# A change to a kernel

A Trainium2 kernel in raw Bass. Each change is traced through the code before it is run; then its result is given, and at the end why.

## The inputs

From the reference program:

~~~python
D_MODEL = 1024
BATCH = 1
SEQ = 512
DEPTH = 1
GRID_W = 64
CTX_LEN = 256
EPS = 1e-6
NA_HEADS = 8
HEAD_DIM = 64
NA_WIDTH = NA_HEADS * HEAD_DIM
NA_ROWS = 8
NA_COLS = 16
ROPE_THETA = 10000.0
SSD_HEADS = 8
SSD_HEAD_DIM = 64
SSD_WIDTH = SSD_HEADS * SSD_HEAD_DIM
SSD_GROUPS = 2
SSD_STATE = 128
SSD_CONV = 3
SSD_CHUNK = 128
GN = SSD_GROUPS * SSD_STATE
XBC_WIDTH = SSD_WIDTH + 2 * GN
MIX_WIDTH = NA_WIDTH + SSD_WIDTH
IN_WIDTH = 3 * NA_WIDTH + SSD_WIDTH + XBC_WIDTH + 2 * SSD_HEADS
D_FF = 2816
FFN_CONV = 3
N_MIXERS = 2
ATT_Q_HEADS = 16
ATT_KV_HEADS = 4
ATT_GROUP = ATT_Q_HEADS // ATT_KV_HEADS
ATT_HEAD_DIM = 64
WINDOW = 128
ATT_BLOCK = 128
REL_BUCKETS = 32
REL_MAX_DIST = 128
RET_HEADS = 4
RET_QK_DIM = D_MODEL // RET_HEADS
RET_V_DIM = 2 * RET_QK_DIM
RET_CHUNK = 128
ROPE_BASE = 10000.0
FFN_HIDDEN = -(-8 * D_MODEL // (3 * 256)) * 256
_drawn_inputs = setup_inputs
def setup_inputs(seed=0):
    out = dict(first_inputs(seed))
    for name, value in second_inputs(seed + 1).items():
        if name != "x":
            out[name + "_2"] = value
    return out
def setup_inputs(seed=0):
    import zlib
    import numpy as np
    out = dict(_drawn_inputs(seed))
    spreads = {}
    factors = {'ctx': 17.372,
     'rpb': 7.085,
     'ssd_conv_b': 8.0,
     'ssd_d': 8.0,
     'ffn_conv_b': 8.0,
     'att_sink_2': 8.0,
     'mix_norm_pre_2': 4.493,
     'mix_norm_post_2': 3.291,
     'ffn_norm_pre_2': 3.019,
     'ffn_norm_post_2': 4.415,
     'c_ctx': 5.075}
    for name, (base, spread) in spreads.items():
        noise = np.random.default_rng([zlib.crc32(name.encode()), seed]).standard_normal(out[name].shape)
        drawn = base * np.exp(spread * noise) if base else spread * noise
        out[name] = __import__('jax').numpy.asarray(drawn.astype(out[name].dtype))
    for name, factor in factors.items():
        out[name] = (out[name] * factor).astype(out[name].dtype)
    return out
~~~

## The kernel

This version passes the check below. Parts that the changes do not touch are left out, as marked.

~~~python
from contextlib import ExitStack
import concourse.bass as bass
import numpy as np
from concourse import mybir
ALU = mybir.AluOpType
ACT = mybir.ActivationFunctionType
F32 = mybir.dt.float32
F32R = mybir.dt.float32r
AX_X = mybir.AxisListType.X
P = 128
D = 1024
DC = D // P
S = 512
CTX = 256
ROWS = 8
# ... lines 16 to 21 left out
QH = 16
BUCKETS, MAX_DIST, WINDOW = 32, 128, 128
NEG = -1e30
BLK = 2048
# ... lines 26 to 32 stand in the diff
KEY_COL = [0, 8, 24, 32]
VARIANT = [0, 1, 1, 2]
VAR_AT = [16, 8, 0]
WT = 48
# ... lines 37 to 50 left out
A_KT, A_KCT, A_X, A_XST, A_BT, A_CT, A_COS, A_SIN, A_TMP = 10752, 12800, 13824, 17920, 19968, 20992, 22016, 22528, 23040
# ... lines 52 to 72 left out
def build(nc, T):
    es = ExitStack()
    with es:
# ... lines 76 to 79 left out
        ps = [es.enter_context(nc.psum_tensor(f"bank{i}", [P, 512], F32)) for i in range(8)]
# ... lines 81 to 93 left out
        with nc.sbuf_tensor("arena", [P, ARENA], F32) as arena:
# ... lines 95 to 122 left out
        neg_max, row_sum, row_inv, sink_e = (view(small, 192 + 16 * k, 16) for k in range(4))
        neg_a = small[:, 368:384]
        neg_sink, sink_in, ctx_top = view(small, 256, 16), view(small, 272, 16), view(small, 288, 16)
# ... lines 126 to 134 left out
        hi_done, lo_done = sem("hi_done"), sem("lo_done")
        half_used = sem("half_used")
        tile_free = sem("tile_free")
# ... lines 138 to 141 left out
        dve_ch = sem("dve_chain")
# ... lines 143 to 145 left out
        tap_done, tap_silu = sem("tap_done"), sem("tap_silu")
# ... lines 147 to 150 left out
        bias_in, bias2_in = sem("bias_in"), sem("bias2_in")
# ... lines 152 to 159 left out
        at1 = {n: sem(f"att1_{n}") for n in ("zero", "scores", "top", "nmax", "probs", "rinv", "norm", "ptr", "pt", "pv", "ohi", "olo")}
        at2 = {n: sem(f"att2_{n}") for n in ("zero", "scores", "nmax", "probs", "sinkin", "sinke", "rinv", "norm",
                                              "ptr", "pt_act", "pt_dve", "pv", "ohi", "olo")}
        sd = {n: sem(f"ssd_{n}") for n in ("tr", "tok", "cs", "col", "wend", "xw", "st", "stf", "cb", "cbf", "bc",
# ... lines 164 to 168 left out
        X, XR, HC = A(A_X, DC, S), A(A_XR, DC, S), A(A_HCTX, DC, CTX)
        row1, row2 = A(A_ROW1, 1024), A(A_ROW2, 1024)
        HID = A(A_HID, FC, S)
        q1, kT, kcT, vcT = view4(arena, A_QT, 4, 2, S), A(A_KT, 4, S), A(A_KCT, 4, CTX), A(A_VCT, 4, CTX)
# ... lines 173 to 175 left out
        cosT, sinT, tmp = A(A_COS, S), A(A_SIN, S), A(A_TMP, 4, 512)
# ... lines 177 to 183 left out
        def high_aside(act, b):
            act.wait_ge(raw_in[b % 2], 16 * (b // 2 + 1))
            nc.scalar.activation(aside[b][0], w_raw[b % 2][:], ACT.Copy).then_inc(hi_done, 1)
        def low_aside(pool, b):
# ... lines 188 to 191 left out
            last.then_inc(lo_done, 1)
# ... lines 193 to 196 left out
        def load_block(sp, b, off=0):
            if b >= 2 or not isinstance(off, int):
                sp.wait_ge(lo_done, (b - 1) + off)
            src = T["w"][bass.ds(b + off, 1)].rearrange("a p n -> p (a n)")
            sp.dma_start(w_raw[b % 2][:], src).then_inc(raw_in[b % 2], 16)
        def high(act, b, off=0, used=None):
# ... lines 203 to 205 left out
            nc.scalar.activation(w_hi[b % 2][:], w_raw[b % 2][:], ACT.Copy).then_inc(hi_done, 1)
        def low(pool, b, off=0, used=None):
# ... lines 208 to 213 left out
            last.then_inc(lo_done, 1)
        def chunk_products(b, ft, bank, k, first=0, final=DC - 1):
            hi, lo = (w[b % 2][:, :].rearrange("p (f k n) -> p f k n", f=2, k=DC) for w in (w_hi, w_lo))
            for m, (w, x) in enumerate(((hi, h_hi), (hi, h_lo), (lo, h_hi))):
                last = nc.tensor.matmul(bank[:, :], w[:, ft, k, :], x[:, k, :], start=k == first and m == 0, stop=k == final and m == 2)
            return last
        def products(pe, b, ft, bank, off=0):
            if ft == 0:
                pe.wait_ge(lo_done, b + 1 + off)
# ... lines 223 to 225 left out
        def lead(pe, b, h_from, between=None):
            pe.wait_ge(lo_done, b + 1)
# ... lines 228 to 235 left out
            pe.wait_ge(lo_done, b + 2)
# ... lines 237 to 240 left out
        def down_products(pe, b, off, gslot, bank_free=None):
            pe.wait_ge(lo_done, b + 1 + off)
# ... lines 243 to 257 left out
            pe.wait_ge(tile_free, bank_free)
# ... lines 259 to 285 left out
        def squares(act, r, c, src, buf, n=S, scale=1.0):
# ... lines 287 to 289 left out
            nc.scalar.activation(buf[:, k % 2, 0:n], src, ACT.Square, scale=scale).then_inc(sq_done, 1)
# ... lines 291 to 319 left out
        def sqrt_table():
            nc.scalar.activation(warm, con_("eps"), ACT.Sqrt)
        def root(act, r, bank, n=S, eps="eps"):
            act.wait_ge(mean_done, r + 1)
            nc.scalar.activation(rcol[r], ps[bank][:, 0:n // P], ACT.Sqrt, bias=con_(eps)).then_inc(root_done, 1)
# ... lines 325 to 327 left out
        def spread(pe, r, bank, n=S, of=None):
            if of is None:
                pe.wait_ge(scale_done, r + 1)
            col = rcol[r] if of is None else of
# ... lines 332 to 334 left out
        def affine(act, m, gain, shift, xn, hb, aside=None, turned=None):
            for c in range(DC):
# ... lines 337 to 339 left out
                nc.scalar.activation(h_hi[:, c, :], src, ACT.Identity, bias=shift(c), scale=gain(c))
                if k >= 2:
                    act.wait_ge(h_low, k - 1)
                nc.scalar.activation(hb[:, c % 2, :], src, ACT.Identity, bias=shift(c),
                                     scale=gain(c)).then_inc(aff_done, 1)
# ... lines 345 to 365 left out
        y_part, y_inverse, y_mean = small[:, 336:344], small[:, 344:348], small[:, 348:352]
# ... lines 367 to 370 left out
        def tokens(v, c0, w):
            return v.rearrange("p (r c) -> p r c", r=ROWS)[:, :, c0:c0 + w]
# ... lines 373 to 385 left out
            TR.append(([v[:, f, at:at + 128] for v, at in src for f in range(2)],
                       btok[:, c:c + 2, :].rearrange("p a b -> p (a b)")))
        N_TR = len(TR)
# ... lines 389 to 395 stand in the diff
            def scores(G, odd):
                j, t, u = G // 4, G % 4, 2 * G + odd
# ... lines 398 to 412 stand in the diff
                last.then_inc(s["ptr"], 1)
            def weigh(G):
                j, t = G // 4, G % 4
                pe.wait_ge(s["pt"], 2 * G + 2)
                if G:
                    pe.wait_ge(s["olo"], 2 * G)
                pair = slice(j * 128, (j + 1) * 128)
                for kb in range(4):
                    v = vkey[:, 2 * t + kb, pair] if kb < 2 else vctx[:, kb - 2, pair]
                    last = nc.tensor.matmul(ps[7][:, 0:256], v, pt1[G % 2][:, kb, :],
                                            start=kb == 0, stop=kb == 3)
                last.then_inc(s["pv"], 1)
            for G in turns:
                if G < NG:
                    scores(G, 0)
                    scores(G, 1)
                if G >= 2:
                    weigh(G - 2)
                if 1 <= G <= NG:
                    turn(G - 1, 0)
                    turn(G - 1, 1)
        def out1(G, odd):
            j, t = G // 4, G % 4
            rows, at = slice(64 * odd, 64 * odd + 64), 128 * odd
            hi, lo = (h[rows, j:j + 1, :].rearrange("p a (r t c) -> p (a t) r c", r=ROWS, t=4)[:, t] for h in (h_hi, h_lo))
            return hi, lo, ps[7][rows, at:at + 128].rearrange("p (r c) -> p r c", r=ROWS)
        def attention1_act(act, turns):
            s = at1
            def exp(G, odd):
                u = 2 * G + odd
# ... lines 443 to 455 stand in the diff
                                     ps[TURN1[u % 4]][:, :].rearrange("p (k q) -> p k q", k=4), ACT.Copy).then_inc(s["pt"], 1)
            def out_high(G):
                act.wait_ge(s["pv"], G + 1)
                for odd in range(2):
                    hi, lo, src = out1(G, odd)
                    nc.scalar.activation(hi, src, ACT.Copy).then_inc(s["ohi"], 1)
            for G in turns:
                if G < NG:
                    exp(G, 0)
                if G >= 2:
                    out_high(G - 2)
                if G < NG:
                    exp(G, 1)
                if 1 <= G <= NG:
                    copy(G - 1, 0)
                    copy(G - 1, 1)
        def attention1_dve(dve, turns):
# ... lines 473 to 483 stand in the diff
                                               accum_out=neg_max[:, col]).then_inc(s["nmax"], 1)
            def inverse(G):
                two = slice(2 * G % 16, 2 * G % 16 + 2)
# ... lines 487 to 493 left out
            for G in turns:
                if 1 <= G <= NG:
                    inverse(G - 1)
                if G < NG:
                    top(G, 0)
                    top(G, 1)
                if G >= 2:
                    out_low(G - 2)
                if G in (5, 7, 9, 11):
                    q = (G - 5) // 2
                    if q == 0:
                        dve.wait_ge(hi_done, B_OUT + 2)
                    part = slice(q * 512, q * 512 + 512)
                    last = nc.vector.tensor_tensor(w_lo[1][:, part], w_raw[1][:, part], w_hi[1][:, part], ALU.subtract)
                    if q == 3:
                        last.then_inc(lo_done, 1)
        def attention1_pool(pool):
            s = at1
            for u in range(2 * NG):
                pool.wait_ge(s["rinv"], u // 2 + 1)
                nc.gpsimd.tensor_scalar(prob1[u % 4], prob1[u % 4], row_inv[:, u % 16:u % 16 + 1], 1.0,
                                        ALU.mult, ALU.mult).then_inc(s["norm"], 1)
        NG = 16
# ... lines 517 to 525 left out
        def attention2_pe(pe):
            s = at2
            def scores(G, hq):
# ... lines 529 to 532 left out
                nc.tensor.matmul(ps[u % 3][:, 0:128 * (hi - lo)], q2[:, 2 * g + hq // 2, t * 128:(t + 1) * 128],
                                 k2[:, g, hq % 2, lo * 128:hi * 128], start=True, stop=True).then_inc(s["scores"], 1)
# ... lines 535 to 569 left out
        def attention2_act(act):
# ... lines 571 to 580 left out
            def copy(G, hq):
# ... lines 582 to 587 left out
                nc.scalar.activation(pt2[:, G % 2, 0:n, hq * 128:(hq + 1) * 128],
                                     ps[3 + hq][:, 0:128 * n].rearrange("p (k q) -> p k q", k=n), ACT.Copy).then_inc(s["pt_act"], 1)
            def out_high(G):
                g, t, lo, hi = span2(G)
                act.wait_ge(s["pv"], G + 1)
                for odd in range(2):
                    nc.scalar.activation(h_hi[64 * odd:64 * odd + 64, 2 * g:2 * g + 2, t * 128:(t + 1) * 128],
                                         heads2(ps[7], odd), ACT.Copy).then_inc(s["ohi"], 1)
            for G in range(NG + 2):
# ... lines 597 to 609 left out
                if G < NG:
                    exp(G, 3)
                    act.wait_ge(s["sinkin"], G + 1)
                    nc.scalar.activation(sink_e[:, four], sink_in[:, four], ACT.Exp).then_inc(s["sinke"], 1)
        def attention2_dve(dve, link):
# ... lines 615 to 617 left out
            def top(G, hq):
                g, t, lo, hi = span2(G)
                u, w, off = 4 * G + hq, 128 * (hi - lo), (1 - (t - lo)) * 128
                dve.wait_ge(s["scores"], u + 1)
                h = 4 * g + hq
                nc.vector.tensor_tensor_reduce(out=ps[u % 3][:, 0:w], in0=ps[u % 3][:, 0:w], in1=b2[:, h, off:off + w], scale=-1.0,
                                               scalar=neg_sink[:, h:h + 1], op0=ALU.add, op1=ALU.min,
                                               accum_out=neg_max[:, u % 16:u % 16 + 1]).then_inc(s["nmax"], 1)
# ... lines 626 to 635 left out
            def out_low(G):
                g, t, lo, hi = span2(G)
                for odd in range(2):
                    dve.wait_ge(s["ohi"], 2 * G + odd + 1)
                    to = (slice(64 * odd, 64 * odd + 64), slice(2 * g, 2 * g + 2), slice(t * 128, (t + 1) * 128))
                    nc.vector.tensor_tensor(h_lo[to], heads2(ps[7], odd), h_hi[to], ALU.subtract).then_inc(s["olo"], 1)
# ... lines 642 to 692 left out
        def ssd_pool():
            pool = nc.gpsimd
            pool.wait_ge(at1["pv"], NG)
# ... lines 696 to 717 left out
        def ssd_pe(pe):
            pe.wait_ge(at1["olo"], 2 * NG)
# ... lines 720 to 728 left out
            def sums(c):
                if c:
                    pe.wait_ge(sd["cb"], 2 * c)
                for g in range(2):
                    last = nc.tensor.matmul(ps[0][:, g * 128:(g + 1) * 128], chunk_of(bT, c)[:, g], chunk_of(cT, c)[:, g],
                                            start=True, stop=True)
                last.then_inc(sd["cb"], 1)
                for d in range(2):
                    n = 2 * c + d
                    if n >= 2:
                        pe.wait_ge(sd["dmin"], n - 1)
                    for h in range(HEADS):
                        col = dtok[:, c, 16 + 8 * d + h:17 + 8 * d + h]
                        last = nc.tensor.matmul(ps[1 + 2 * d + h // 4][:, (h % 4) * 128:(h % 4 + 1) * 128],
                                                col.to_broadcast([P, P]), tri[d], start=True, stop=True)
                    last.then_inc(sd["bc"], 1)
            def outputs(c):
                pe.wait_ge(sd["m"], 2 * c + 2)
                pe.wait_ge(sd["cbf"], 2 * c + 2)
                if c >= 2:
                    pe.wait_ge(sd["yf"], c - 1)
                for h in range(HEADS):
                    hp, hh = h // 2, h % 2
                    out = ps[5 + c % 2][64 * hh:64 * hh + 64, hp * 128:(hp + 1) * 128]
                    cols = slice(h * 64, h * 64 + 64)
                    for d in range(2):
                        u = 2 * (c % 2) + d
                        nc.tensor.matmul(out, hin[:, 4 * d + c, cols], c_exp[u][:, h, :], start=d == 0, stop=False)
                        last = nc.tensor.matmul(out, x_dt[u][:, cols], decay[u][:, h, :], start=False, stop=d == 1)
                last.then_inc(sd["y"], 1)
            def y_mean(c):
                pe.wait_ge(sd["sq"], c + 1)
                for f in range(4):
                    last = nc.tensor.matmul(ps[7][:, c:c + 1], y_sq[:, f, :], con_("mean512")[:, 0:1], start=f == 0, stop=f == 3)
# ... lines 763 to 776 stand in the diff
                last = nc.tensor.matmul(ps[7][:, t * P:(t + 1) * P], y_root[:, t:t + 1].to_broadcast([P, P]), ident, start=True, stop=True)
            last.then_inc(sd["root"], 1)
        def ssd_act(act):
            for n in range(9):
                if n < 8:
# ... lines 782 to 785 left out
                    for half in range(2):
                        last = nc.scalar.activation(ex[d][:, 4 * half:4 * half + 4, :].rearrange("p a b -> p (a b)"),
                                                    ps[1 + 2 * d + half][:, :], ACT.Exp)
                    last.then_inc(sd["e"], 1)
                if n:
                    act.wait_ge(sd["dmin"], n)
# ... lines 792 to 797 stand in the diff
            nc.scalar.activation(y_root, ps[7][:, 0:4], ACT.Sqrt, bias=con_("eps")).then_inc(sd["root"], 1)
            for hp in range(4):
                act.wait_ge(sd["yn"], hp + 1)
                nc.scalar.activation(h_hi[:, 4 + hp, :], xsT[:, hp, :], ACT.Copy).then_inc(sd["hi"], 1)
# ... lines 802 to 806 left out
        def ssd_dve(dve, link):
# ... lines 808 to 821 left out
            def exponents(n):
                c, d = n // 2, n % 2
                if d == 0:
                    dve.wait_ge(sd["cb"], 2 * c + 1)
# ... lines 826 to 831 left out
                    last.then_inc(sd["cb"], 1)
# ... lines 833 to 835 left out
                for half in range(2):
                    col = cscol[:, d, c * 8 + 4 * half:c * 8 + 4 * half + 4].unsqueeze(2).to_broadcast([P, 4, 128])
                    last = nc.vector.tensor_tensor(decay[n % 4][:, 4 * half:4 * half + 4, :],
                                                   ps[1 + 2 * d + half][:, :].rearrange("p (h i) -> p h i", h=4), col, ALU.subtract)
                link(last)
                nc.vector.tensor_scalar(decay[n % 4], decay[n % 4], 0.0, None, ALU.min).then_inc(sd["dmin"], 1)
            def factors(n):
                c, d = n // 2, n % 2
                dve.wait_ge(sd["dexp"], n + 1)
                cb = cbm[c % 2][:, 2 * d:2 * d + 2, :].unsqueeze(2).to_broadcast([P, 2, 4, 128])
                nc.vector.tensor_tensor(groups(decay[n % 4]), groups(decay[n % 4]), cb, ALU.mult).then_inc(sd["cbf"], 1)
# ... lines 847 to 877 left out
        def _(sp):
            sp.dma_start(par[:], T["par"]).then_inc(par_in, 16)
            for k in range(8):
# ... lines 881 to 888 left out
                if k == 5:
                    sp.dma_start(HC, T["ctx"].rearrange("p (c n) -> p c n", c=DC)).then_inc(ctx_in, 16)
            load_block(sp, 0)
            load_block(sp, 1)
# ... lines 893 to 895 left out
            sp.wait_ge(h_low, 8)
            sp.dma_start(arena[0:32, A_CON2:A_CON2 + 1024], T["con2"]).then_inc(con2_in, 16)
            load_block(sp, 2)
# ... lines 899 to 915 stand in the diff
                for u in range(2):
                    load_block(sp, B_UP + u, 2 * i)
                    load_ada(sp, T["ada2"][bass.ds(u + 2 * i, 1)].rearrange("a p n -> p (a n)"), 24 + u, 2 * i)
            for u in range(2):
                load_block(sp, B_DOWN + u)
            for u in range(2):
                load_block(sp, B_DOWN + 2 + u)
            for u in range(2):
                load_ada(sp, T["ada2"][22 + u], 46 + u)
            with sp.Fori(0, 4) as i:
                for u in range(2):
                    load_block(sp, B_DOWN + 4 + u, 2 * i)
            load_block(sp, 50)
# ... lines 929 to 933 left out
            with sp.Fori(0, 3) as i:
                for u in range(2):
                    load_block(sp, 51 + u, 2 * i)
            load_block(sp, 57)
            load_block(sp, 58)
            with sp.Fori(0, 16) as i:
                for u in range(2):
                    load_block(sp, 59 + u, 2 * i)
            load_block(sp, 91)
# ... lines 943 to 949 left out
        def _(pool):
# ... lines 951 to 960 left out
            lows(8, B_OUT - 8)
            low(pool, B_OUT)
# ... lines 963 to 1003 left out
        def _(pe):
# ... lines 1005 to 1036 left out
            def w_in_tile(n, off=0, ctx=True):
                pe.wait_ge(tile_free, n - 3 + off)
                if ctx:
                    if n % 2 == 0:
                        pe.wait_ge(lo_done, n // 2 + 1 + off // 2)
                    ctx_product(n, off)
                products(pe, n // 2, n % 2, ps[n % 4], off // 2)
            pe.wait_ge(lo_done, 1)
            for k in range(DC - 1):
                pe.wait_ge(h_low, k + 1)
                for ft in (0, 1):
                    chunk_products(0, ft, ps[ft], k)
            pe.wait_ge(row1_out, 2)
            pe.wait_ge(lo_done, 2)
            for ft in (0, 1):
                for k in range(DC - 1):
                    chunk_products(1, ft, ps[2 + ft], k)
# ... lines 1054 to 1056 left out
            for ft in (0, 1):
                chunk_products(0, ft, ps[ft], DC - 1).then_inc(half_used, 1)
            for ft in (0, 1):
                ctx_product(2 + ft)
                chunk_products(1, ft, ps[2 + ft], DC - 1).then_inc(half_used, 1)
            pe.wait_ge(con2_in, 16)
            nc.tensor.matmul(ps[7][0:16, :], par_("relb", 32), onehot, start=True, stop=True).then_inc(brow_done, 1)
            def turn_group(k):
                if k >= 2:
                    pe.wait_ge(tr_out, k - 1)
                if k == 0:
                    pe.wait_ge(tile_free, 8)
# ... lines 1069 to 1078 left out
            def dt_products():
                pe.wait_ge(wdt_ready, 1)
                pe.wait_ge(tr_out, 12)
                for k in range(DC):
                    col = slice(16 * k, 16 * k + 16)
                    for m, (w, x) in enumerate(((wdt_hi, h_hi), (wdt_hi, h_lo), (wdt_lo, h_hi))):
                        nc.tensor.matmul(ps[6][0:16, :], w[:, col], x[:, k, :], start=k == 0 and m == 0, stop=k == DC - 1 and m == 2)
# ... lines 1086 to 1092 left out
                    last = nc.tensor.transpose(ps[4][:, 16 * c:16 * c + 16], dtraw[:, c * 128:(c + 1) * 128], ident[0:16, 0:16])
                last.then_inc(sd["tr"], 1)
            def dt_sums():
                pe.wait_ge(sd["tok"], 1)
# ... lines 1097 to 1103 stand in the diff
                if n == 15:
# ... lines 1105 to 1120 stand in the diff
                    for n in range(4):
                        pe.wait_ge(tile_free, f0 + n - 3 + 4 * i)
                        products(pe, b0 + n // 2, n % 2, ps[n], 2 * i)
            def last_turn(b, f):
                for n in (0, 1):
                    pe.wait_ge(tile_free, f + n - 3)
                    products(pe, b, n, ps[n])
                pe.wait_ge(tile_free, f)
                pe.wait_ge(lo_done, b + 2)
                for k in range(4):
                    for ft in (0, 1):
                        last = chunk_products(b + 1, ft, ps[2 + ft], k)
                last.then_inc(low_chunks_read, 1)
                for ft in (0, 1):
# ... lines 1135 to 1144 stand in the diff
                for t in (0, 1):
                    pe.wait_ge(g_split, g0 + t + 1)
                    down_products(pe, b0 + t, 0, t, bank_free if t == 0 else None)
# ... lines 1148 to 1153 left out
                pe.wait_ge(lo_done, b0 + 8)
                for k in (4, 5, 6, 7, 2, 3, 0, 1):
                    if k in (2, 0):
                        pe.wait_ge(g_split, g0 + (10 if k == 2 else 11))
                    for ft in (0, 1):
                        last = chunk_products(b0 + 7, ft, ps[ft], k, None, 1)
                        if k == 1:
                            last.then_inc(half_used, 1)
                for f in range(2, DC):
                    b = b0 + 7 + f // 2
                    if f % 2 == 0:
                        pe.wait_ge(lo_done, b + 1)
                    for k in range(DC):
                        last = chunk_products(b, f % 2, ps[f], k, None, DC - 1)
                        if f == DC - 1 and k == 5:
                            mean_head(pe, r, SQ2, 4)
# ... lines 1170 to 1176 stand in the diff
                    last = chunk_products(B_OUT, ft, ps[ft], k)
                    if k == DC - 1:
                        last.then_inc(half_used, 1)
# ... lines 1180 to 1183 left out
            for ft in (0, 1):
                for k in range(4, DC):
                    last = chunk_products(B_OUT + 1, ft, ps[2 + ft], k)
                last.then_inc(half_used, 1)
            rest(B_OUT, F_OUT, 2)
# ... lines 1189 to 1191 left out
            pe.wait_ge(tile_free, F_UP)
# ... lines 1193 to 1201 left out
            def residual_spread():
                pe.wait_ge(res_scale, 1)
                spread(pe, 3, 6, of=res_col).then_inc(scale_out, 1)
            lead(pe, B_QKV, 16, between=residual_spread)
            def one_tile(b0, f0, n):
                pe.wait_ge(tile_free, f0 + n - 3)
# ... lines 1208 to 1231 left out
            pe.wait_ge(tile_free, F_QKV + 4)
# ... lines 1233 to 1239 left out
            pe.wait_ge(tile_free, F_UP2)
            attention2_pe(pe)
            pe.wait_ge(at2["olo"], 2 * NG)
            def output_products():
                for j in range(2):
                    pe.wait_ge(lo_done, B_O + j + 1)
# ... lines 1246 to 1251 left out
                pe.wait_ge(lo_done, B_O + 4)
# ... lines 1253 to 1257 left out
            def lead_turned():
# ... lines 1259 to 1270 left out
                pe.wait_ge(lo_done, B_UP2 + 1)
# ... lines 1272 to 1279 left out
                pe.wait_ge(lo_done, B_UP2 + 2)
# ... lines 1281 to 1284 left out
            def down_rows(b0, g0, bank_free):
                pe.wait_ge(g_split, g0 + 1)
                pe.wait_ge(lo_done, b0 + 1)
                w = row_weights(b0)
                for ts in ((2, 3), (0, 1)):
                    if ts[0] == 0:
                        pe.wait_ge(tile_free, bank_free)
# ... lines 1292 to 1297 left out
                def whole(t, off=0):
                    pe.wait_ge(g_split, g0 + t + 1 + off)
                    pe.wait_ge(lo_done, b0 + t + 1 + off)
# ... lines 1301 to 1312 left out
                pe.wait_ge(lo_done, b0 + 11)
# ... lines 1314 to 1320 left out
        def _(act):
# ... lines 1322 to 1334 left out
            nc.scalar.activation(final_eps, final_eps, ACT.Sqrt, bias=con_("eps")).then_inc(root_final, 1)
# ... lines 1336 to 1345 left out
            nc.scalar.activation(wdt_hi[:], wdt[:], ACT.Copy).then_inc(wdt_h, 1)
            act.wait_ge(hctx_scaled, 1)
            for c in range(DC):
                nc.scalar.activation(hc_hi[:, c, :], HC[:, c, :], ACT.Identity, bias=mod1[:, c, 1:2], scale=gain1[:, c, 1:2]).then_inc(hctx_high, 1)
                act.wait_ge(hctx_high, 2 * c + 1)
                nc.scalar.activation(HC[:, c, :], HC[:, c, :], ACT.Identity, bias=mod1[:, c, 1:2],
                                     scale=gain1[:, c, 1:2]).then_inc(hctx_high, 1)
            taps = 0
            for n, (kind, j) in enumerate(KINDS):
# ... lines 1355 to 1361 left out
                if kind in ("xs", "b", "c"):
                    m = {"xs": 0, "b": 4, "c": 6}[kind] + j
                    todo = [({"xs": xsT, "b": bT, "c": cT}[kind], ps[n % 4][:, :], tmp[:, 2, :], half_used, tile_free)]
                    if n < N_CTX:
                        todo.append(({"xs": xscT, "b": bcT}[kind], ps[4 + n % 2][:, 0:CTX], tmp[:, 3, 0:CTX], ctx_done, ctx_free))
                    for dst, src, buf, made, summed in todo:
# ... lines 1368 to 1371 left out
                        nc.scalar.activation(buf, src, ACT.Identity, bias=conv[:, 3, m:m + 1],
                                             scale=conv[:, 1, m:m + 1]).then_inc(tap_done, 1)
                        act.wait_ge(summed, n + 1)
                        nc.scalar.activation(dst[:, j, :], buf, ACT.Silu).then_inc(tap_silu, 1)
                if kind == "v":
                    act.wait_ge(half_used, n + 1)
                    act.wait_ge(tile_free, n)
                    for t in range(4):
                        last = nc.scalar.activation(v_win[t][:, j, :].rearrange("p (r c) -> p r c", r=ROWS),
                                                    tokens(ps[n % 4][:, :], KEY_COL[t], 32), ACT.Copy)
                    last.then_inc(tile_free, 1)
                if kind == "z" and j == 0:
                    act.wait_ge(dt_done, 1)
                    nc.scalar.activation(dtraw[:, 0:S], ps[6][0:16, :], ACT.Copy)
                    nc.scalar.activation(dtraw[:, S:], ps[7][0:16, 0:CTX], ACT.Copy).then_inc(dt_act, 1)
                if kind == "z" and j == 1:
                    nc.scalar.activation(neg_a, par_("alog"), ACT.Exp).then_inc(dt_act, 1)
                    act.wait_ge(dt_dve, 1)
# ... lines 1390 to 1395 stand in the diff
                    nc.scalar.activation(zT[:, j, :], ps[n % 4][:, :], ACT.Silu).then_inc(tile_free, 1)
                if kind == "q":
                    act.wait_ge(half_used, n + 1)
                    act.wait_ge(tile_free, n - 1)
                    act.wait_ge(tap_silu, taps)
                    for q in range(4):
                        to, of = slice(32 * q, 32 * q + 32), slice(32 * (q ^ 1), 32 * (q ^ 1) + 32)
                        last = nc.scalar.activation(tmp[to, 2 + n % 2, :], ps[n % 4][of, :], ACT.Copy)
                    last.then_inc(rot_done, 1)
                for k in TR_AFTER.get(n, ()):
                    act.wait_ge(tr_done, k + 1)
                    if k == 16:
                        act.wait_ge(ada_used, 24)
                    nc.scalar.activation(TR[k][1], ps[6 + k % 2][:, :], ACT.Copy).then_inc(tr_out, 1)
# ... lines 1410 to 1413 left out
                if kind == "q" and j == 1:
                    act.wait_ge(sd["col"], 1)
                    nc.scalar.activation(wend, tmp48, ACT.Exp).then_inc(sd["wend"], 1)
# ... lines 1417 to 1423 stand in the diff
            def gate(b0, f0, conv_taps, u, i=0):
                act.wait_ge(tile_free, f0 + 2 * u - 2 + 4 * i)
                act.wait_ge(half_used, 2 * b0 + 2 * u + 1 + 4 * i)
                buf, bank = HB2[:, u % 2, :], ps[2 * (u % 2)]
                if conv_taps:
                    j = 2 * i + u
                    nc.scalar.activation(buf, bank[:, :], ACT.Identity, bias=fconv[:, 3, bass.ds(j, 1)],
                                         scale=fconv[:, 1, bass.ds(j, 1)]).then_inc(tap_done, 1)
                    act.wait_ge(tile_free, f0 + 2 * u + 1 + 4 * i)
# ... lines 1433 to 1436 left out
            def glu(b0, f0, conv_taps, n):
# ... lines 1438 to 1441 left out
                for t in range(2):
                    act.wait_ge(low_chunks_read, n)
                    nc.scalar.activation(h_hi[:, 2 * t:2 * t + 2, :], HID[:, 2 * t:2 * t + 2, :], ACT.Copy).then_inc(g_hi, 1)
                gate(b0, f0, conv_taps, 21)
            def hidden_high(chunk, slot):
                nc.scalar.activation(h_hi[:, slot:slot + 2, :], HID[:, chunk, :], ACT.Copy).then_inc(g_hi, 1)
            def down_act(b0, f_end, squares_of, blocks_after):
                act.wait_ge(tile_free, f_end)
# ... lines 1450 to 1465 left out
                sqrt_table()
# ... lines 1467 to 1478 left out
            for k in range(2):
                act.wait_ge(row2_done, 1)
                nc.scalar.activation(row2[:, 512 * k:512 * k + 512], ps[5 + k][:, :], ACT.Copy).then_inc(row2_out, 1)
            for n in range(8):
                act.wait_ge(tile_free, F_OUT + n + 1)
# ... lines 1484 to 1503 left out
            def residual_root():
                act.wait_ge(res_mean, 1)
                nc.scalar.activation(res_col, ps[4][:, 4:8], ACT.Sqrt, bias=con_("eps")).then_inc(res_root, 1)
# ... lines 1507 to 1519 left out
            for j in range(4):
                act.wait_ge(prow_ps, j + 1)
                nc.scalar.activation(prow[j // 2][:, 512 * (j % 2):512 * (j % 2) + 512], ps[4 + j][:, :], ACT.Copy).then_inc(prow_out, 1)
# ... lines 1523 to 1526 left out
            act.wait_ge(at2["olo"], 2 * NG)
# ... lines 1528 to 1531 left out
            def y_statistic(q, t):
                squared = junk if q < 4 else junk_end
                for h in range(2):
                    act.wait_ge(o_done, 2 * q + h + 1)
                    col = 2 * t + h
                    nc.scalar.activation(squared[:, h, :], ps[col][:, :], ACT.Square, accum_out=y_part[:, col:col + 1]).then_inc(o_sq, 1)
                act.wait_ge(o_sq, 2 * q + 2)
                act.wait_ge(o_bias, q + 1)
                nc.scalar.activation(y_inverse[:, t:t + 1], y_part[:, 2 * t + 1:2 * t + 2], ACT.Sqrt, bias=y_mean[:, t:t + 1],
                                     scale=1.0 / D).then_inc(o_root, 1)
            def x_statistic(t):
# ... lines 1543 to 1546 left out
                nc.scalar.activation(x_inverse[:, t:t + 1], x_part[:, 2 * t:2 * t + 1], ACT.Sqrt, bias=x_mean[:, t:t + 1],
                                     scale=1.0 / D).then_inc(x_root, 1)
                act.wait_ge(x_inv, t + 1)
                nc.scalar.activation(XN[:, t, 512:D], XRT[:, t, 512:D], ACT.Copy, scale=x_inverse[:, t:t + 1]).then_inc(xn_right, 1)
# ... lines 1551 to 1557 left out
            act.wait_ge(tile_free, F_UP2 + 44)
# ... lines 1559 to 1575 left out
        def _(dve):
# ... lines 1577 to 1633 left out
            def rope(src, dst, scale, turned=None):
                if turned is not None:
                    dve.wait_ge(rot_done, turned + 1)
                nc.vector.scalar_tensor_tensor(out=tmp[:, 0, :], in0=src[:, :], scalar=scale, in1=cosT, op0=ALU.mult, op1=ALU.mult)
                if turned is None:
                    for q in range(4):
                        to, of = slice(32 * q, 32 * q + 32), slice(32 * (q ^ 1), 32 * (q ^ 1) + 32)
                        last = nc.vector.scalar_tensor_tensor(out=tmp[to, 1, :], in0=src[of, :], scalar=scale, in1=sinT[to],
                                                              op0=ALU.mult, op1=ALU.mult)
                    link(last)
                    nc.vector.tensor_tensor(dst, tmp[:, 0, :], tmp[:, 1, :], ALU.add).then_inc(tile_free, 1)
                    return
                link(nc.vector.scalar_tensor_tensor(out=tmp[:, 1, :], in0=tmp[:, 2 + turned % 2, :], scalar=scale, in1=sinT,
                                                    op0=ALU.mult, op1=ALU.mult))
                for odd in range(2):
                    rows = slice(64 * odd, 64 * odd + 64)
                    one, two = (tmp[rows, k, :].rearrange("p (r t c) -> p r t c", r=ROWS, t=4) for k in range(2))
                    last = nc.vector.tensor_tensor(dst[rows, odd, :].rearrange("p (t r c) -> p r t c", t=4, r=ROWS), one, two, ALU.add)
                last.then_inc(tile_free, 1)
            def dt_step(j):
# ... lines 1654 to 1664 left out
                elif j == 1:
# ... lines 1666 to 1668 left out
                    link(nc.vector.reciprocal(r[2], r[2]))
                    link(nc.vector.tensor_tensor(r[1], r[1], r[2], ALU.mult))
                    link(nc.vector.tensor_tensor(r[3], r[3], r[1], ALU.add))
# ... lines 1672 to 1678 stand in the diff
                    for d in range(2):
                        last = nc.vector.tensor_tensor(tmp48[:, d, :].rearrange("p (c h) -> p c h", c=6), tot[:, d],
                                                       cscol[:, d, :].rearrange("p (c h) -> p c h", c=6), ALU.subtract)
                    last.then_inc(sd["col"], 1)
            taps = 0
            for n, (kind, j) in enumerate(KINDS):
# ... lines 1685 to 1688 left out
                if n and kind != "v":
                    dve.wait_ge(tile_free, n)
                if n < N_CTX and kind in "kv":
                    dve.wait_ge(ctx_done, n + 1)
                    if kind == "k":
                        nc.vector.tensor_scalar(kcT[:, j, :], cbank, -1.0, None, ALU.mult).then_inc(ctx_free, 1)
# ... lines 1695 to 1698 left out
                if kind == "k":
                    rope(bank, kT[:, j, :], 1.0)
                elif kind == "q":
# ... lines 1702 to 1706 left out
                elif kind in ("xs", "b", "c"):
# ... lines 1708 to 1710 left out
                    outer_taps(tmp[:, 2, :], bank, conv, slice(m, m + 1), S, tile_free)
                    if n < N_CTX:
                        taps += 1
                        dve.wait_ge(tap_done, taps)
                        outer_taps(tmp[:, 3, 0:CTX], cbank, conv, slice(m, m + 1), CTX, ctx_free)
# ... lines 1716 to 1721 left out
                if 8 <= n < 16:
                    add_ada1(n + 8)
                if n == 15:
# ... lines 1725 to 1737 stand in the diff
            attention1_dve(dve, range(2, NG + 2))
            ssd_dve(dve, link)
            dve.wait_ge(x_again, 16)
            for n in range(8):
                dve.wait_ge(half_used, 2 * B_OUT + n + 1)
                nc.vector.scalar_tensor_tensor(out=XR[:, n, :], in0=ps[n % 4][:, :], scalar=modb[:, n:n + 1], in1=XR[:, n, :],
                                               op0=ALU.mult, op1=ALU.add).then_inc(tile_free, 1)
# ... lines 1745 to 1753 left out
            def gated(u, i=0):
                j, buf, bank = 2 * i + u, HB2[:, u % 2, :], 2 * (u % 2)
                dve.wait_ge(tap_done, 14 + u + 1 + 2 * i)
                outer_taps(buf, ps[bank], fconv, bass.ds(j, 1), S, tile_free)
# ... lines 1758 to 1761 left out
                nc.vector.tensor_tensor(HID[:, bass.ds(j, 1), :].rearrange("p a n -> p (a n)"), buf, ps[bank + 1][:, :],
                                        ALU.mult).then_inc(tile_free, 1)
# ... lines 1764 to 1811 left out
            for n in range(12):
                dve.wait_ge(half_used, 2 * B_QKV + n + 1)
                bank = ps[n % 4]
                if n < 2:
                    dve.wait_ge(at2["zero"], 1)
                    for k in range(4):
                        to, of = slice(64 * (k % 2), 64 * (k % 2) + 64), slice(64 * (k // 2), 64 * (k // 2) + 64)
# ... lines 1819 to 1823 left out
                last.then_inc(tile_free, 1)
# ... lines 1825 to 1830 left out
            def add_row(q, t, post):
                dve.wait_ge(o_sq, 2 * q + 1)
                nc.vector.tensor_scalar(y_mean[:, t:t + 1], y_part[:, 2 * t:2 * t + 1], 1.0 / D, EPS, ALU.mult, ALU.add).then_inc(o_bias, 1)
# ... lines 1834 to 1868 left out
            def gated2(u, i=0):
                dve.wait_ge(tap_silu, 36 + u + 1 + 2 * i)
                dve.wait_ge(half_used, 2 * B_UP2 + 2 * u + 2 + 4 * i)
                nc.vector.tensor_tensor(HID[:, bass.ds(2 * i + u, 1), :].rearrange("p a n -> p (a n)"), HB2[:, u % 2, :],
                                        ps[2 * (u % 2) + 1][:, :], ALU.mult).then_inc(tile_free, 2)
# ... lines 1874 to 1987 left out
~~~

## The check

Each version is built for the chip and then run in the instruction-level simulator with its race detector on. The run must end, and the outputs must be finite and agree with the reference within bounds. A version can fail by a data race, a semaphore race, a deadlock, NaN or inf, wrong values, a read of memory that it has not written, or a refusal by the build. The simulator fills memory that was never written with NaN and refuses most reads of bytes that still belong to an earlier tile.

## Change 1, to the kernel above

~~~diff
--- before.py
+++ after.py
@@ -26,7 +26,7 @@
 B_IN, B_OUT, B_UP, B_DOWN = 0, 12, 16, 38
 B_QKV, B_O, B_UP2, B_DOWN2, B_END = 49, 55, 59, 81, 92
 KINDS = [("k", j) for j in range(4)] + [("v", j) for j in range(4)] + [("xs", j) for j in range(4)] \
-    + [("b", 0), ("b", 1), ("c", 0), ("c", 1)] + [("z", j) for j in range(4)] + [("q", j) for j in range(4)]
+    + [("b", 0), ("b", 1), ("c", 0), ("c", 1)] + [("z", j) for j in range(3)] + [("q", j) for j in range(4)] + [("z", 3)]
 COLS = {"q": 0, "k": 512, "v": 1024, "z": 1536, "xs": 2048, "b": 2560, "c": 2816}
 N_CTX = 14
 DT_COL = 3072
@@ -389,7 +389,7 @@
         TR_AFTER = {8: (0, 1), 9: (2, 3), 10: (4, 5), 11: (6, 7), 12: (8, 9), 13: (10, 11), 16: (12, 13), 17: (14, 15), 18: (16, 17), 19: (18,)}
         TAPS_OF_XS, TAPS_OF_BCT = 8, 12
         NG = 16
-        TURN1 = (4, 5, 6, 3)
+        SCORE1, TURN1 = (4, 5, 6), (0, 1, 2, 3)
         prob1, pt1 = [A(at, 512) for at in A_PROB], [A(at, 4, 256) for at in A_PT]
         def attention1_pe(pe, turns):
             s = at1
@@ -398,15 +398,15 @@
                 if u >= 3:
                     pe.wait_ge(s["probs"], u - 2)
                 q = q1[:, j, odd, t * 128:(t + 1) * 128]
-                nc.tensor.matmul(ps[u % 3][:, 0:256], q, tokens(kT[:, j, :], KEY_COL[t], 32), start=True, stop=True)
-                nc.tensor.matmul(ps[u % 3][:, 256:512], q, kcT[:, j, :], start=True, stop=True).then_inc(s["scores"], 1)
+                nc.tensor.matmul(ps[SCORE1[u % 3]][:, 0:256], q, tokens(kT[:, j, :], KEY_COL[t], 32), start=True, stop=True)
+                nc.tensor.matmul(ps[SCORE1[u % 3]][:, 256:512], q, kcT[:, j, :], start=True, stop=True).then_inc(s["scores"], 1)
             def turn(G, odd):
                 u = 2 * G + odd
                 pe.wait_ge(s["norm"], u + 1)
                 if u >= 4:
                     pe.wait_ge(s["pt"], u - 3)
-                elif u == 3:
-                    pe.wait_ge(tile_free, 24)
+                else:
+                    pe.wait_ge(tile_free, 21 + u)
                 for kb in range(4):
                     part = slice(kb * 128, (kb + 1) * 128)
                     last = nc.tensor.transpose(ps[TURN1[u % 4]][:, part], prob1[u % 4][:, part], ident)
@@ -443,13 +443,13 @@
                 act.wait_ge(s["nmax"], u + 1)
                 if u >= 4:
                     act.wait_ge(s["ptr"], u - 3)
-                nc.scalar.activation(prob1[u % 4], ps[u % 3][:, :], ACT.Exp, scale=-1.0, bias=neg_max[:, u % 16:u % 16 + 1],
+                nc.scalar.activation(prob1[u % 4], ps[SCORE1[u % 3]][:, :], ACT.Exp, scale=-1.0, bias=neg_max[:, u % 16:u % 16 + 1],
                                      accum_out=row_sum[:, u % 16:u % 16 + 1]).then_inc(s["probs"], 1)
             def copy(G, odd):
                 u = 2 * G + odd
                 act.wait_ge(s["ptr"], u + 1)
                 if u == 0:
-                    act.wait_ge(tile_free, 24)
+                    act.wait_ge(tile_free, 23)
                 if G >= 2:
                     act.wait_ge(s["pv"], G - 1)
                 nc.scalar.activation(pt1[G % 2][:, :, 128 * odd:128 * odd + 128],
@@ -473,11 +473,11 @@
             s = at1
             def top(G, odd):
                 j, t, u = G // 4, G % 4, 2 * G + odd
-                local = ps[u % 3][:, 0:256].rearrange("p (r c) -> p r c", r=ROWS)
+                local = ps[SCORE1[u % 3]][:, 0:256].rearrange("p (r c) -> p r c", r=ROWS)
                 at, col = VAR_AT[VARIANT[t]], slice(u % 16, u % 16 + 1)
                 dve.wait_ge(s["scores"], u + 1)
                 nc.vector.tensor_tensor(local, local, mask[:, VARIANT[t]], ALU.add).then_inc(s["top"], 1)
-                nc.vector.tensor_reduce(ctx_top[:, col], ps[u % 3][:, 256:512], AX_X, ALU.min).then_inc(s["top"], 1)
+                nc.vector.tensor_reduce(ctx_top[:, col], ps[SCORE1[u % 3]][:, 256:512], AX_X, ALU.min).then_inc(s["top"], 1)
                 dve.wait_ge(s["top"], 2 * u + 2)
                 nc.vector.tensor_tensor_reduce(out=local, in0=local, in1=bias_w[:, :, 2 * j + odd, at:at + 32], scale=-1.0,
                                                scalar=ctx_top[:, col], op0=ALU.add, op1=ALU.min,
@@ -763,14 +763,25 @@
                 last.then_inc(sd["mean"], 1)
             sums(0)
             pe.wait_ge(sd["stf"], 10)
-            for c in range(4):
-                if c < 3:
-                    sums(c + 1)
+            def lead_half(k):
+                for n in range(4):
+                    chunk_products(B_OUT + n // 2, n % 2, ps[n], k)
+            for c in range(3):
+                sums(c + 1)
                 outputs(c)
-                if c >= 2:
-                    y_mean(c - 2)
+            y_mean(0)
+            pe.wait_ge(lo_done, B_OUT + 2)
+            pe.wait_ge(sd["cb"], 8)
+            pe.wait_ge(sd["e"], 8)
+            pe.wait_ge(sd["dmin"], 8)
+            lead_half(0)
+            y_mean(1)
+            lead_half(1)
+            outputs(3)
             y_mean(2)
+            lead_half(2)
             y_mean(3)
+            lead_half(3)
         def y_spread(pe):
             pe.wait_ge(sd["root"], 2)
             for t in range(4):
@@ -792,6 +803,7 @@
                     nc.scalar.activation(decay[(n - 1) % 4], decay[(n - 1) % 4], ACT.Exp).then_inc(sd["dexp"], 1)
                 if n >= 6 and n % 2 == 0:
                     y_squares(act, n // 2 - 3)
+            sqrt_table()
             y_squares(act, 2)
             y_squares(act, 3)
             act.wait_ge(sd["mean"], 4)
@@ -899,17 +911,17 @@
             load_block(sp, 3)
             sp.wait_ge(brow_sb, 1)
             sp.dma_start(brow_dram, brow).then_inc(brow_out, 16)
-            for b in range(4, 11):
+            for b in range(4, 12):
                 load_block(sp, b)
             sp.wait_ge(ada_used, 24)
             for r in range(ROWS):
                 sp.dma_start(ada[16 * r:16 * r + 16, 0:3072], T["rpb"][:, (7 - r) * NA_HEADS * WT:(15 - r) * NA_HEADS * WT]).then_inc(bias_in, 16)
             sp.dma_start(ada[:, 3072:3840], T["mask"]).then_inc(bias_in, 16)
+            for b in range(12, 16):
+                load_block(sp, b)
             src = bass.AP(tensor=brow_dram.tensor, offset=0, ap=[[512, QH], [0, P], [1, 512]])
             sp.wait_ge(brow_out, 16)
             sp.dma_start(copies_dram, src).then_inc(copies_out, 16)
-            for b in range(11, 16):
-                load_block(sp, b)
             sp.wait_ge(sd["y"], 4)
             sp.dma_start(XR, T["x"].rearrange("p (c n) -> p c n", c=DC)).then_inc(x_again, 16)
             with sp.Fori(0, 11) as i:
@@ -1097,7 +1109,7 @@
                 nc.tensor.matmul(ps[5][:, 0:48], trif, dtok[:, :, 16:24], start=True, stop=True)
                 nc.tensor.matmul(ps[5][:, 48:96], trib, dtok[:, :, 24:32], start=True, stop=True)
                 nc.tensor.matmul(ps[5][:, 96:192], ones, dtok[:, :, 16:32], start=True, stop=True).then_inc(sd["cs"], 1)
-            for n in range(4, 23):
+            for n in range(4, 22):
                 w_in_tile(n, ctx=n < N_CTX)
                 for k in TR_AFTER.get(n, ()):
                     turn_group(k)
@@ -1105,16 +1117,16 @@
                     dt_products()
                 elif n == 16:
                     turn_dt()
-                elif n == 19:
+                elif n == 18:
                     dt_sums()
-            pe.wait_ge(bias_in, 16 * 9)
-            pe.wait_ge(tile_free, 22)
-            attention1_pe(pe, range(1))
-            w_in_tile(23, ctx=False)
-            pe.wait_ge(tile_free, 23)
+            pe.wait_ge(tile_free, 20)
             pe.wait_ge(tr_out, N_TR)
             pe.wait_ge(sd["wend"], 2)
-            attention1_pe(pe, range(1, NG + 2))
+            attention1_pe(pe, range(1))
+            w_in_tile(22, ctx=False)
+            attention1_pe(pe, range(1, 2))
+            w_in_tile(23, ctx=False)
+            attention1_pe(pe, range(2, NG + 2))
             ssd_pe(pe)
             def tiles(b0, f0, turns):
                 with pe.Fori(0, turns) as i:
@@ -1135,10 +1147,6 @@
                     for k in range(4, DC):
                         last = chunk_products(b + 1, ft, ps[2 + ft], k)
                     last.then_inc(half_used, 1)
-            def lead_half(k0, k1):
-                for k in range(k0, k1):
-                    for n in range(4):
-                        chunk_products(B_OUT + n // 2, n % 2, ps[n], k)
             def rest(b0, f0, turns):
                 tiles(b0 + 2, f0 + 4, turns - 1)
             def down(b0, g0, r, bank_free):
@@ -1170,7 +1178,6 @@
                     last.then_inc(half_used, 1)
                 mean_last(pe, r, SQ2, 4)
             y_spread(pe)
-            lead_half(0, 4)
             for k in range(4, DC):
                 pe.wait_ge(sd["lo"], k - 3)
                 for ft in (0, 1):
@@ -1390,6 +1397,8 @@
                     nc.scalar.activation(dt_col[1], dt_col[1], ACT.Exp).then_inc(dt_act, 1)
                     act.wait_ge(dt_dve, 3)
                     nc.scalar.activation(dt_col[3], dt_col[2], ACT.Ln).then_inc(dt_act, 1)
+                if n == 23:
+                    attention1_act(act, range(1, 2))
                 if kind == "z":
                     act.wait_ge(half_used, n + 1)
                     act.wait_ge(tile_free, n)
@@ -1417,7 +1426,7 @@
                     nc.scalar.activation(cdec[:, :], ps[5][:, 96:192], ACT.Exp).then_inc(sd["wend"], 1)
                 if kind == "q" and j == 2:
                     attention1_act(act, range(1))
-            attention1_act(act, range(1, 4))
+            attention1_act(act, range(2, 4))
             high(act, B_OUT + 1)
             attention1_act(act, range(4, NG + 2))
             ssd_act(act)
@@ -1672,7 +1681,7 @@
                     link(nc.vector.scalar_tensor_tensor(out=dtok[:, :, 0:16], in0=r[0], scalar=0.0, in1=r[3], op0=ALU.max, op1=ALU.add))
                     nc.vector.tensor_tensor(dtok[:, :, 16:32], dtok[:, :, 0:16], neg_a.unsqueeze(1).to_broadcast([P, 6, 16]), ALU.mult)\
                         .then_inc(sd["tok"], 1)
-                elif j == 3:
+                elif j == 2:
                     dve.wait_ge(sd["cs"], 1)
                     link(nc.vector.tensor_copy(cscol, ps[5][:, 0:96].rearrange("p (d m) -> p d m", d=2)))
                     tot = ps[5][:, 96:192].rearrange("p (c d h) -> p d c h", c=6, d=2)
@@ -1725,13 +1734,13 @@
                     dve.wait_ge(ada_used, 24)
                     nc.vector.scalar_tensor_tensor(out=gain2, in0=modb[:, 16:24], scalar=1.0, in1=par_("norm2"), op0=ALU.add,
                                                    op1=ALU.mult).then_inc(modb_ready, 1)
-                if n == 21:
+                if n == 20:
                     dve.wait_ge(sd["wend"], 2)
                     for d in range(2):
                         w = wend[:, d, :].rearrange("p (c h) -> p c h", c=6)
                         last = nc.vector.tensor_tensor(w, w, dtok[:, :, 8 * d:8 * d + 8], ALU.mult)
                     last.then_inc(sd["wend"], 1)
-                if n == 22:
+                if n == 21:
                     dve.wait_ge(bias_in, 16 * 9)
                     attention1_dve(dve, range(1))
             dve.wait_ge(sd["wend"], 3)
~~~

### Trace

1. The hunks in order.
- KINDS: z3 moves to n=23; q0..q3 move from n=20..23 to n=19..22.
- SCORE1/TURN1: score banks become 4,5,6 and turn banks 0,1,2,3.
- scores/turn (PE): new banks; turn waits `tile_free, 21 + u` for u<4.
- exp/copy (ACT): bank; copy at u=0 waits tile_free 23.
- top (DVE): bank.
- ssd_pe: `lead_half(k)` moves in among the SSD outputs (banks 0..3); waits on lo_done, cb, e and dmin.
- ssd_act: an added `sqrt_table()`.
- sp: order of block loads 11..15 against the bias and copies transfers.
- pe body: dt_sums after n=18; attention turns interleaved with tiles 22 and 23; the old lead_half definition and call go.
- act body: `attention1_act(act, range(1, 2))` at n=23, then range(2,4).
- dve body: dt_step branch j==2; wend at n=20; first attention turn at n=21.

2. KINDS, tile by tile. k is 0..3, v 4..7, xs 8..11, b 12,13, c 14,15, z0..z2 16..18, q0 19, q1 20, q2 21, q3 22, z3 23. Tile n uses bank n%4, so q0 is in bank 3, q1 in 0, q2 in 1, q3 in 2 and z3 in 3. N_CTX=14 is untouched. Host packing of the weight columns is left out.

3. The q path has a parity in it. ACT writes the rotated copy with `tmp[to, 2 + n % 2, :]` and then `last.then_inc(rot_done, 1)`. DVE does `dve.wait_ge(rot_done, turned + 1)` and reads `in0=tmp[:, 2 + turned % 2, :]`. Do the two slots still agree?
- The call giving `turned` is left out and unchanged. Printed code increments rot_done once per q tile, so the value for q_j is fixed by the passing code: wait j+1, parity of n=20+j. That is j, or n-20.
- Before: q0 at n=20 writes tmp 2 and turned=0 reads tmp 2; q1 at n=21 uses tmp 3. They agree.
- After, with turned=j: q0 at n=19 writes tmp slot 3, and DVE reads slot 2. q1 at n=20 writes slot 2, and DVE reads slot 3. q2 writes slot 3 and DVE reads 2. q3 writes slot 2 and DVE reads 3. They never agree.
- After, with turned=n-20: q0 gives -1, so the wait is for 0, and slot 2+(-1%2)=3 is read. The slot is right but the wait is empty.

4. Are those accesses ordered? Case turned=j. DVE at n=19 reads tmp slot 2 after rot_done 1. ACT at n=20 writes tmp slot 2 after `half_used, 21`, `tile_free, 19` and `tap_silu`. The rope of q0 is what raises tile_free from 19 to 20, through `last.then_inc(tile_free, 1)`, so waiting for 19 does not cover it. Does half_used 21 cover it indirectly? PE's tile 20 needs only `tile_free, n - 3` = 17, so no. The transposed group after n=19 (TR 18) needs tr_done and does not wait on the q0 rope. Thus the write of q1's rotation and the read by q0's rope are unordered: a data race.
In the case n-20, DVE's read of slot 3 at n=19 has no wait on ACT's rotation of that tile; `dve.wait_ge(tile_free, n)` is 19, which says only that tile 18 is freed. That too is a data race.

5. Would the old guard have protected the intended slot? `tile_free, n - 1` at n=21 is 20, met after q0's rope, which protects the slot two tiles back. It relies on the reader using the slot of its own n. With the parity flipped, the reader uses the slot the next tile writes, one tile away, and the guard is one short. The finding stands.

6. Remaining places: dt. dt_sums at n=18 waits `tok` 1, raised in dt_step(1), whose ACT partner is at z1, n=17. DVE's j==2 branch waits `cs`. ACT at q1 (n=20) waits `col`, raised at n=18. DVE at n=20 waits `wend` 2, which ACT raises at n=20. No cycle.

7. Attention banks. Before turn 0, PE waits tile_free 20 (q0 done), tr_out N_TR and wend 2, so banks 4..6 have had their last printed readers, cdec's read of bank 5 included. Turn u writes bank u after tile_free 21+u: u=0 tile 20, u=1 tile 21, u=2 tile 22, u=3 tile 23. Each wait matches the tile that last held that bank.
PE trip G=1 issues scores(1,·), then turn(0,·) with waits 21 and 22, then tile 23 into bank 3 after tile_free 20. ACT's copy at u=0 waits 23, met by q3's rope before z3. These close.

8. DVE turn G=1 is not in the printed calls (`range(1)` and `range(2, NG + 2)`), and belongs to left-out lines. ACT at n=23 needs nmax 4 from it; its place cannot be checked here.

9. lead_half in ssd_pe writes banks 0..3 with `chunk_products`, reading h_hi chunks 0..3. Banks 1..4 are the bc banks; waits on `e` 8 and `dmin` 8 cover the readers in 1..4, and `cb` 8 covers the DVE readers of bank 0. h_hi chunks 0..3 come from attention, ordered by `olo` 2*NG at ssd_pe's start. No other matmul into banks 0..3 is issued between: outputs(3) uses bank 6 and y_mean bank 7. So the open accumulation groups are not cleared by another start, which the Trainium skill's PSUM page makes the danger. Closed.

10. sqrt_table only issues a Sqrt ACTIVATE into `warm`; Square follows it. The load reorder waits on lo_done through load_block; blocks remain ascending and the bias still waits ada_used 24. The low pass order is left out. No fault is shown.

11. Weighing. The certain fault is the flipped parity of the rotation slot: the q1 rotation's ACT write and the q0 rope's DVE read of the same tmp slot (or the unguarded read in the alternative) are unordered. Wrong q values would also follow if the run continued, but the race detector meets the pair during tiles 19 and 20, before any output is compared. Forecast: a data race on tmp; wrong values come second.

Verdict before the run: it fails with a data race (chance of passing: 6 in 100).

### Result

The version failed with a data race.

~~~text
RaceCondition: Single-core race (core 0)
WRITE(arena) without proper synchronization with prior op READ(arena) which is DVE instruction #186, but this WRITE is only synchronized with DVE instructions through #181.
Prior Instruction I-7545 : DVE TensorScalarPtr out=[dt.float32@arena_set+23552:[[28672, 128], [1, 512]]] in=[dt.float32@arena_set+24064:[[28672, 128], [1, 512]], 0.125, dt.float32@arena_set+22528:[[28672, 128], [1, 512]]] op0=AluOpType.mult reverse0=False op1=AluOpType.mult reverse1=False apply_transpose=False is_tensor_scalar_addr=False is_scalar_tensor_tensor=True is_tensor_tensor_scan=False negate_second_output=False  update:S[dve_chain]++1
Current Instruction I-5875 : ACT Activation wait:S[tap_silu]>=14 out=[dt.float32@arena_set+24064:[[28672, 32], [1, 512]]] in=[dt.float32@bank0_set+16384:[[512, 32], [1, 512]], 0, 1, 0] func=ActivationFunctionType.Copy 
~~~

## Trying a fix

Steps 3 and 4 found this, in their case turned=j: 24064 is A_TMP + 1024, tmp slot 2, which q0's rope reads (I-7545, scale 0.125) while ACT's I-5875 rotates q1 out of bank0 at n=20. The writer must choose its slot by j.

~~~diff
--- before.py
+++ after.py
@@ -1410,5 +1410,5 @@
                     for q in range(4):
                         to, of = slice(32 * q, 32 * q + 32), slice(32 * (q ^ 1), 32 * (q ^ 1) + 32)
-                        last = nc.scalar.activation(tmp[to, 2 + n % 2, :], ps[n % 4][of, :], ACT.Copy)
+                        last = nc.scalar.activation(tmp[to, 2 + j % 2, :], ps[n % 4][of, :], ACT.Copy)
                     last.then_inc(rot_done, 1)
                 for k in TR_AFTER.get(n, ()):
~~~

With `2 + j % 2` q0 and q2 use slot 2, q1 and q3 slot 3, as the rope likely reads them. The guard `tile_free, n - 1` is then 20 for q2 and 21 for q3, so each slot's last rope is over. No count or space changes. The open risk is a second fault that the race hid, above all the place of DVE's attention turn 1 in left-out lines, beside tiles 22 and 23. Chance of passing: 66 in 100.

The patched version passed the check.

The pass confirms that choosing ACT's slot by `j` cures the fault, and that no second fault stood behind it in this check; the patched version was not run on a chip. No wait is added, and nothing of the change is given up. The cause and the forecast took the index `j` for `turned` from a left-out call; the pass bears that out. DVE's attention turn 1, whose place is in left-out lines, raised no fault either.

## Why change 1 failed

The deciding rule comes from the code: the writer and the reader must index one slot for the same item, and the guard `tile_free, n - 1` allows reuse only two tiles later. Before the change, q0 stood at the even position n=20, so `n % 2` and `turned % 2` agreed; that even start protected these lines.

A chip would be harmed too (not run): by the code, q0's rope reads slot 2 while its rotation lies in slot 3, so q is wrong whatever the timing.

The trace in hindsight. Step 3 decided it by setting `2 + n % 2` beside `2 + turned % 2`; step 4 found that 19 stops short of q0's rope. The call that passes `turned` is left out, so step 3 kept two cases, j and n-20. The patched version settles j: with n-20 its q0 would write slot 2 and read slot 3, and it passed. Step 8 and the low pass order in step 10 rested on left-out lines; the patch touches neither, and the patched version passed. Wrong values, named second, would come from the same slot mismatch, which the patched version lacks.

To carry over. When loop items are reordered, check each buffer slot picked from the position's parity against the other engine's index for that slot, and recount the reuse guard.
